# A change to a kernel

A Trainium2 kernel in Tile. Each change is traced through the code before it is run; then its result is given, and at the end why.

## The inputs

From the reference program:

~~~python
D_MODEL = 2048
BATCH = 1
SEQ = 256
DEPTH = 1
DEC_BATCH = 8
DEC_SEQ = 4
PAST_LEN = 2048
PAGE_SIZE = 128
HEAD_DIM = 64
D_RWKV = D_MODEL // 2
N_HEADS = D_RWKV // HEAD_DIM
RANK_W = 64
RANK_A = 64
RANK_G = 160
D_SHIFT = 3 * D_RWKV + RANK_W + RANK_A + RANK_G
D_POOL = D_MODEL // 2
POOL_WINDOWS = (2, 4, 8, 16)
N_POOL_GROUPS = len(POOL_WINDOWS)
POOL_GROUP = D_POOL // N_POOL_GROUPS
POOL_HIST = max(POOL_WINDOWS) - 1
D_IN = D_SHIFT + D_POOL + 2 * D_MODEL
D_FF = 5632
CONV_W = 3
NORM_EPS = 1e-6
GN_EPS = 64e-5
kernel_name = 'rwkv7_pool_gated_hybrid_step'
_first_inputs = setup_inputs
_narrow_inputs = setup_inputs
~~~

The reference program's inputs, by name, type and shape:

~~~text
x_prompt: float32 [1, 256, 2048]
x_sample: float32 [8, 4, 2048]
state_shift: float32 [1, 8, 1, 3360]
state_wkv: float32 [1, 8, 16, 64, 64]
state_pool: float32 [1, 8, 15, 1024]
state_conv: float32 [1, 8, 2, 5632]
norm_pre_mix: float32 [1, 2048]
w_in: float32 [1, 2048, 8480]
mu_shift: float32 [1, 3360]
w0: float32 [1, 1024]
w2: float32 [1, 64, 1024]
a0: float32 [1, 1024]
a2: float32 [1, 64, 1024]
g2: float32 [1, 160, 1024]
k_k: float32 [1, 1024]
k_a: float32 [1, 1024]
r_k: float32 [1, 16, 64]
lnx_w: float32 [1, 1024]
lnx_b: float32 [1, 1024]
w_branch_a: float32 [1, 1024, 2048]
pool_w: float32 [1, 4, 256, 256]
pool_scale: float32 [1, 1024]
w_branch_b: float32 [1, 1024, 2048]
w_out: float32 [1, 2048, 2048]
norm_post_mix: float32 [1, 2048]
norm_pre_ffn: float32 [1, 2048]
w_ffn_in: float32 [1, 2048, 11264]
conv_w: float32 [1, 3, 5632]
conv_b: float32 [1, 5632]
w_ffn_out: float32 [1, 5632, 2048]
norm_post_ffn: float32 [1, 2048]
~~~

## The kernel

This version passes the check below. Parts that the changes do not touch are left out, as marked.

~~~python
import math
from contextlib import ExitStack
import numpy as np
import concourse.bass as bass
import concourse.tile as tile
from concourse import mybir
from concourse._compat import with_exitstack
F32 = mybir.dt.float32
F32R = mybir.dt.float32r
AF = mybir.ActivationFunctionType
ALU = mybir.AluOpType
AX = mybir.AxisListType
PSUM = bass.MemoryType.PSUM
DRAM = bass.MemoryType.DRAM
P = 128
D = 2048
KD = D // P
TP = 256
NB = 8
NS = 4
N = TP + NB * NS
DR = 1024
DP = 1024
DFF = 5632
NF = DFF // P
C = 64
NCH = TP // C
# ... lines 28 to 31 left out
HIST = 15
EPS = 1e-6
GN_EPS = 64e-5
DCY = -0.5 * math.exp(-0.5)
# ... lines 36 to 44 stand in the diff
    ("rkv", 1), ("pool", 1), ("rkv", 1), ("b", 16), ("rkv", 1), ("gate", 6), ("rkv", 1), ("gate", 10), ("ga", 15),
)
THIRDS = ((0, 16), (16, 16), (32, 12))
VEC = {}
_o = 0
for _n, _w in (
    ("g1", 16), ("mu", NZ), ("w0", 8), ("a0", 8), ("kk", 8), ("ka", 8), ("rk", 8), ("lw", 8), ("lb", 8),
    ("psc", 8), ("g2", 16), ("g3", 16), ("cw0", NF), ("cw1", NF), ("cw2", NF), ("cb", NF), ("g4", 16),
# ... lines 53 to 58 left out
for _n, _w in (
    ("ident", 128), ("ones", 128), ("bones", 128), ("gmask", 128), ("smask", 64), ("bmask", 8),
    ("scan", TP), ("inv0", 256), ("icnt", 16), ("eps", 1), ("gneps", 1), ("urow", 1),
# ... lines 62 to 73 left out
    same = (p[:, None] // 64 == p[None, :] // 64).astype(np.float32)
# ... lines 75 to 92 left out
def hybrid_step(ctx: ExitStack, tc: tile.TileContext, t):
    nc = tc.nc
    act, dve, pool, pe = nc.scalar, nc.vector, nc.gpsimd, nc.tensor
    cst = ctx.enter_context(tc.tile_pool(name="cst", bufs=1))
    wp = ctx.enter_context(tc.tile_pool(name="wp", bufs=3))
    xp = ctx.enter_context(tc.tile_pool(name="xp", bufs=1))
    psa = ctx.enter_context(tc.tile_pool(name="psa", bufs=3, space=PSUM))
    psb = ctx.enter_context(tc.tile_pool(name="psb", bufs=3, space=PSUM))
    psg = ctx.enter_context(tc.tile_pool(name="psg", bufs=2, space=PSUM))
# ... lines 102 to 109 left out
    def add_together(aps, nk=KD):
        us = [[] for _ in aps]
        for k0 in range(0, nk, 4):
            for a, u in zip(aps, us):
                u.append(len(units))
                units.append((a[:, k0:k0 + 4, :], 4))
        return us
    w_in = t["w_in"]
    seq_lo = add_together([w_in[24], w_in[25], t["w_g1"], w_in[26], w_in[27]])
    seq_pool, seq_pw, seq_rkv, seq_zgb, seq_bb, seq_zga = {}, {}, seq_lo[3:], [], [], []
    for kind, n in ORDER:
        for _ in range(n):
            if kind == "rkv":
                first = len(seq_rkv)
                seq_rkv += [add_units(w_in[26 + i], KD) for i in range(first, first + 6 - first % 6)]
            elif kind == "pool":
                for q, m in enumerate(PORDER):
                    seq_pool[m] = add_units(w_in[m], KD)
                    if q % 2 == 0 and q:
                        seq_pw[PORDER[q - 1] // 2] = add_units(t["pool_w"][:, 4 * (PORDER[q - 1] // 2):][:, :4], 4)
                seq_zga.append(add_units(w_in[50], KD))
                seq_pw[PORDER[-1] // 2] = add_units(t["pool_w"][:, 4 * (PORDER[-1] // 2):][:, :4], 4)
            elif kind == "b":
                seq_bb.append(add_units(t["w_branch_b"][len(seq_bb)], 8))
            elif kind == "gate":
                seq_zgb.append(add_units(w_in[8 + len(seq_zgb)], KD))
            else:
                seq_zga.append(add_units(w_in[50 + len(seq_zga)], KD))
    seq_ba = add_together([t["w_branch_a"][j] for j in range(BT)], 8)
    seq_ba += [add_units(t["w_branch_a"][j], 8) for j in range(BT, 16)]
    seq_out = [add_units(t["w_out"][j], KD) for j in range(16)]
    wf = t["w_ffn_in"]
    seq_ffn = []
# ... lines 143 to 155 stand in the diff
            if i in (4, 4 + 5, 4 + 10):
                x_load((i - 4) // 5 + 1)
            ap, nk = units[i]
            m = ap.shape[2]
            w = wp.tile([P, UK, P], F32, tag="raw", name="raw", bufs=7)
            if i:
                nc.sync.dma_start(out=w[:, :nk, :m], in_=ap)
            raw[i] = w
            cursor["load"] += 1
    def split_to(u):
        while cursor["split"] <= min(u, len(units) - 1):
            i = cursor["split"]
            load_to(i)
# ... lines 169 to 176 stand in the diff
            parts[i] = (hi, lo)
            cursor["split"] += 1
    later, lanes = [], []
    def defer(fn, slots=1):
        later.append([slots, fn])
# ... lines 182 to 184 left out
    class Lane:
        def __init__(self):
            self.todo, self.wait, self.until = [], 0, None
            lanes.append(self)
        def step(self):
# ... lines 190 to 207 left out
    def advance(half=False):
        if half:
            lane2.step()
            return
        for e in later:
            e[0] -= 1
        while later and later[0][0] <= 0:
            later.pop(0)[1]()
        for lane in lanes:
            lane.step()
    def drain_side():
        drain_later()
        while any(lane.todo for lane in lanes):
            for lane in lanes:
                lane.step()
    lane1, lane2, lane3 = Lane(), Lane(), Lane()
    def three(ps, hi, lo, xh, xl, start, stop):
        pe.matmul(ps, hi, xh, start=start, stop=False)
# ... lines 226 to 233 stand in the diff
        m, nk = units[u][0].shape[2], units[u][1]
        for j in range(nk):
            three(ps[:m, :N], hi[:, j, :m], lo[:, j, :m], xh[k + j], xl[k + j], k + j == 0, k + j == n - 1)
            if j % 4 == 3 or j == nk - 1:
                advance()
            elif j % 4 == 1:
                advance(True)
        return k + nk
    def dense(us, xh, xl):
        ps = psa.tile([P, 512], F32, tag="acc", name="acc")
        n = sum(units[u][1] for u in us)
        k = 0
        for u in us:
            k = dense_unit(ps, u, xh, xl, k, n)
        return ps
    def dense_together(uss, xh, xl, pools):
        pss = [p.tile([P, 512], F32, tag=tag, name="acc") for p, tag in pools]
# ... lines 251 to 256 stand in the diff
    xe = ExitStack()
    xr_p = xe.enter_context(tc.tile_pool(name="xr", bufs=1, side="right"))
    nc.scalar.dma_start(out=vec, in_=t["vec"])
# ... lines 260 to 264 left out
    def x_load(q):
        xq = xr_p.tile([P, 4, N], F32, name=f"xr{q}")
        xr.extend(xq[:, i] for i in range(4))
        if q == 0:
            load_to(0)
# ... lines 270 to 272 left out
            load_to(1)
# ... lines 274 to 277 left out
    load_to(15)
    def v_(name, i, n=1):
        return vec[:, VEC[name] + i:VEC[name] + i + n]
    def c_(name):
# ... lines 282 to 291 stand in the diff
    def exact_parts(h, l, src, held=False):
        i = act.copy(out=h, in_=src)
        if held:
            pin(i)
        dve.tensor_tensor(l, src, h.bitcast(F32), op=ALU.subtract)
    def rstd_of(sums, name, where):
        ps = psb.tile([P, 512], F32, tag="s", name="ps_rstd")
        for i, a in enumerate(sums):
            pe.matmul(ps[:, :N], ones, a, start=i == 0, stop=i == len(sums) - 1)
        r = where.tile([P, N], F32, tag=f"rstd_{name}", name=f"rstd_{name}")
        act.activation(out=r, in_=ps[:, :N], func=AF.Sqrt, scale=1.0 / D, bias=c_("eps"))
        dve.reciprocal(r, r)
        return r
    TC = N // 3
    def rstd_spread(sums, where, between=()):
        ps = psb.tile([P, 3, 2], F32, tag="s", name="ps_sum")
        for i, a in enumerate(sums):
            for c in range(3):
                pin(pe.matmul(ps[0:TC, c], a[:, c * TC:(c + 1) * TC], ones[:, 0:2],
                              start=i == 0 and c == 0, stop=i == len(sums) - 1 and c == 2))
            if i < len(between):
                between[i]()
        q = where.tile([TC, 3, 1], F32, tag="rq", name="rq")
        pin(act.activation(out=q, in_=ps[0:TC, :, 0:1], func=AF.Sqrt, scale=1.0 / D, bias=c_("eps")[0:TC]))
        pin(dve.reciprocal(q, q))
        dg = where.tile([TC, 3, TC], F32, tag="dg", name="dg")
        pin(dve.tensor_tensor(
            dg, ident[0:TC, 0:TC].unsqueeze(1).to_broadcast([TC, 3, TC]), q.to_broadcast([TC, 3, TC]), op=ALU.mult
        ))
        pr = psb.tile([P, 512], F32, tag="s", name="ps_spread")
        pin(pe.matmul(pr[:, :N], ones[0:TC], dg.rearrange("p c t -> p (c t)"), start=True, stop=True))
        return pr[:, :N]
    acc = cst.tile([P, N], F32, tag="acc1", name="acc1")
    xh, xl = [None] * KD, [None] * KD
    norms = {}
    def first_parts(k):
        xh[k], xl[k] = scaled_parts(k, xr[k], v_("g1", k))
    def first_squares(k):
# ... lines 330 to 332 left out
        sq = xr_p.tile([P, N], F32, tag="sq", name="sq", bufs=3)
        act.activation(out=sq, in_=xr[k], func=AF.Square)
        pool.tensor_tensor(acc, acc, sq, op=ALU.add)
# ... lines 336 to 355 left out
    pss = dense_together(seq_lo, xh, xl, [(psb, "s"), (psg, "g"), (psg, "g"), (psa, "acc"), (psa, "acc")])
# ... lines 357 to 368 left out
    def shift_mix(z, ps, m, out, then=None):
# ... lines 370 to 394 left out
    def then_g(z):
        act.activation(out=z, in_=z, func=AF.Tanh, scale=0.5)
        dve.tensor_scalar(z, z, 0.5, 0.5, op0=ALU.mult, op1=ALU.add)
# ... lines 398 to 400 left out
    def then_g1():
        then_g(zg1)
        act.copy(out=zg1_s, in_=zg1)
        dve.tensor_tensor(zg1_s[32:64], zg1[32:64], zg1_s[32:64].bitcast(F32), op=ALU.subtract)
    pool.memset(sh_out[:, 26, :], 0.0)
    shift_mix(24, pss[0], P, zwa, then_wa)
    shift_mix(25, pss[1], P, zg0, then_g0)
    drain_later()
    shift_mix(26, pss[2], 96, zg1, then_g1)
    xe.close()
    pe2, pe3 = ExitStack(), ExitStack()
    kp = pe2.enter_context(tc.tile_pool(name="kp", bufs=1, side="right"))
    G = 2
    W2 = [P, G, N]
    NC2 = NCH * G
    HALF = (slice(0, 64), slice(64, 128))
    VR = (slice(0, 32), slice(64, 96))
    UR = (slice(32, 64), slice(96, 128))
    def arow(par, blk):
        o = (64 if par == 0 else 0) + 32 * blk
# ... lines 421 to 426 stand in the diff
        kkr = kp.tile(W2, F32, tag="t2", name="kkr")
        sq = kp.tile(W2, F32, tag="t3", name="sq")
        for i in range(G):
            pin(act.activation(out=kkr[:, i], in_=kx[:, i], func=AF.Copy, scale=v_("kk", p0 + i)))
        act.activation(out=sq, in_=kkr, func=AF.Square)
# ... lines 432 to 437 left out
        for i in range(G):
            m = p0 + i
            for dst, h, row in ((thw, HALF[0], 0), (tha, HALF[1], 1)):
                ps = psb.tile([P, 512], F32, tag="s", name="ps_w")
                ms = slice(i * P, (i + 1) * P)
                three(ps[:, :N], lo_h[h, ms], lo_l[h, ms], zwa_h[h], zwa_l[h], True, True)
                act.activation(out=dst[:, i], in_=ps[:, :N], func=AF.Tanh, scale=0.5, bias=der[:, row, m:m + 1])
        ps = psb.tile([P, NC2 + G, 2], F32, tag="s", name="ps_n")
        for i, par in heads:
            h, o = HALF[par], HALF[1 - par]
            for c in range(NCH):
# ... lines 449 to 456 stand in the diff
        dve.reciprocal(wr[:, :NC2], wr[:, :NC2])
        for par in range(2):
            dve.tensor_scalar(wr[UR[par], NC2:], ps[UR[par], NC2:, 0:1], 1e-24, None, op0=ALU.max)
            dve.reciprocal(wr[UR[par], NC2:], wr[UR[par], NC2:])
        yield
        ld = thw
        dve.tensor_scalar(ld, thw, DCY, DCY, op0=ALU.mult, op1=ALU.add)
        cum = kp.tile(W2, F32, tag="t3", name="cum")
        for i in range(G):
            dve.tensor_tensor_scan(cum[:, i, :TP], c_("scan"), ld[:, i, :TP], 0.0, op0=ALU.mult, op1=ALU.add)
        pool.tensor_copy(cum[:, :, TP:TP + NB], ld[:, :, TP:TP + NB])
        for s in range(1, NS):
            o = TP + s * NB
            pool.tensor_tensor(cum[:, :, o:o + NB], cum[:, :, o - NB:o], ld[:, :, o:o + NB], op=ALU.add)
# ... lines 471 to 476 left out
        act.activation(out=eN, in_=cum, func=AF.Exp, scale=-1.0)
# ... lines 478 to 480 left out
        pool.tensor_copy(dch, eP[:, :, C - 1:TP:C])
        pool.tensor_copy(dsm, eP[:, :, N - NB:])
        kq = kp.tile(W2, F32, tag="t5", name="kq")
        for i in range(G):
            m = p0 + i
            dve.tensor_scalar(
                kq[:, i], tha[:, i], der[:, 2, m:m + 1], der[:, 3, m:m + 1], op0=ALU.mult, op1=ALU.add
# ... lines 488 to 493 left out
        AR = (k2[0] if g % 2 else kp).tile([P, 2, G, N], F32, tag="AR", name="AR")
# ... lines 495 to 500 left out
        KB = kp.tile([P, NCH, G, 2, C], F32, tag="KB", name="KB")
        KBs = kp.tile([P, G, 2, 32], F32, tag="KBs", name="KBs")
# ... lines 503 to 506 left out
        for eng, src, flip in ((dve, kq, 0), (pool, bb, 1)):
            for par in range(2):
                h, slot = HALF[par], par ^ flip
                eng.tensor_tensor(
                    KB[h, :, :, slot, :].rearrange("p c g t -> p g c t"),
                    src[h, :, :TP].rearrange("p g (c t) -> p g c t", c=NCH),
                    eN[h, :, :TP].rearrange("p g (c t) -> p g c t", c=NCH),
                    op=ALU.mult,
                )
        for slot, src in enumerate((kq, bb)):
            pool.tensor_tensor(KBs[:, :, slot, :], src[:, :, TP:], eN[:, :, TP:], op=ALU.mult)
        ready[g] = (vv, AR, KB, KBs, wr, dch, dsm)
# ... lines 519 to 523 left out
        for i in range(G):
            ps = psb.tile([P, 512], F32, tag="s", name="ps_b")
            pe.matmul(ps[:, :N], bones_r, rh[:, i], start=True, stop=False)
            pe.matmul(ps[:, :N], bones_r, rl[:, i], start=False, stop=True)
            dve.tensor_tensor(bv[:, i], ps[:, :N], vv[:, i], op=ALU.mult)
            act.activation(out=bv[:, i], in_=bv[:, i], func=AF.Identity, bias=v_("lb", p0 + i))
            bvs[g, i] = bv[:, i]
    arms = []
# ... lines 532 to 538 stand in the diff
        Gm = kp.tile([P, 2, NC2, 2 * C], F32, tag="Gm", name="Gm")
        gm = c_("gmask").unsqueeze(1).to_broadcast([P, 2 * G, 2 * C])
        for c2 in range(0, NCH, 2):
# ... lines 542 to 555 stand in the diff
        dA = drm.tile([32, 32, 32], F32, tag="dA", name="dA")
        dW = drm.tile([32, 32, 32], F32, tag="dW", name="dW")
        for par in range(2):
            o = HALF[1 - par]
            pool.tensor_tensor(
                Gm[o, par, :, C:], Gm[o, par, :, C:], wr[o, :NC2].to_broadcast([64, NC2, C]), op=ALU.mult
            )
            for blk in range(2):
                q = par * 16 + blk * 8
                pool.dma_start(
                    out=dA[q:q + 8].rearrange("q i t -> i q t"), in_=Gm[arow(par, blk), par, :, C + 32 * blk:C + 32 * blk + 32]
                )
        BK = kp.tile([P, NC2, 2 * C], F32, tag="BK", name="BK")
        for c2 in range(0, NCH, 2):
            ps = psb.tile([P, 512], F32, tag="s", name="ps_t")
            for j in range(4):
                c, i = c2 + j // 2, j % 2
                pe.transpose(ps[:, j * P:(j + 1) * P], KB[:, c, i].rearrange("p s t -> p (s t)"), ident)
            act.copy(out=BK[:, c2 * G:(c2 + 2) * G].rearrange("p a t -> p (a t)"), in_=ps)
        yield 2
        UV = kp.tile([P, NC2, 2, C], F32, tag="UV", name="UV")
        UV0 = kp.tile([P, G, C], F32, tag="UV0", name="UV0")
        ps = psb.tile([P, 512], F32, tag="s", name="ps_v")
        for c in range(NCH):
            for i, par in heads:
                h = HALF[par]
                o = (c * G + i) * C
                pe.matmul(ps[h, o:o + C], vv[h, i, c * C:(c + 1) * C], ident[h, h], start=True, stop=True)
        for par in range(2):
# ... lines 585 to 592 stand in the diff
        Ab = kp.tile([P, 32, 32], F32, tag="Ab", name="Ab")
        for rg in range(4):
            nc.sync.dma_start(out=Ab[rg::4], in_=dA)
        S0 = kp.tile([P, G, NB, C], F32, tag="S0", name="S0")
        nc.sync.dma_start(out=S0, in_=t["st_wkv"][:, p0:p0 + G])
        def inverse():
            yield 2 * IWAIT
            pin(dve.memset(Ab.rearrange("p a b -> p (a b)")[:, 0:1024:33], 1.0))
            wt = kp.tile([P, 2, 8, 32], F32, tag="inv", name="wt")
            Wb, tmp = wt[:, 0], wt[:, 1]
            dve.tensor_copy(Wb, c_("inv0").rearrange("p (a b) -> p a b", a=8))
            work = 0
            for tt in range(1, 32):
                n = tt + 1
                dve.tensor_tensor(
                    tmp[:, :, :n], Wb[:, :, :n], Ab[:, :n, tt].unsqueeze(1).to_broadcast([P, 8, n]), op=ALU.mult
# ... lines 609 to 617 stand in the diff
        yield from inverse()
        low = kp.tile([P, 2, G * P], F32, tag="Ab", name="low")
        g2a, g2b = low[:, 0], low[0:96, 1]
        nc.sync.dma_start(out=g2a, in_=t["g2a"][:, gc])
        nc.sync.dma_start(out=g2b, in_=t["g2b"][:, gc])
        W = kp.tile([P, NC2, C], F32, tag="W", name="W")
        pool.memset(W, 0.0)
        for par in range(2):
# ... lines 626 to 631 left out
        if g == 0:
            arms.append(k2[0].tile([P, G, NB * (C + 1)], F32, tag="arm", name="arm"))
            pool.memset(arms[0], 0.0)
        arm = arms[0]
        Yt = k2[0].tile([P, NC2 + G, C], F32, tag="Yt", name="Yt")
        def sample():
            for i in range(G):
                pool.tensor_copy(
                    arm[:, i].rearrange("p (b x) -> p b x", b=NB)[:, :, 0:2 * NS * NB]
                    .rearrange("p b (a s e) -> p b a s e", a=2, e=NB)[:, :, :, :, 0],
                    AR[:, :, i, TP:].rearrange("p a (s b) -> p b a s", b=NB),
                )
            KBd = kp.tile([P, G, 2, 32], F32, tag="X", name="KBd", bufs=2)
            for i in range(G):
                pool.tensor_tensor(
                    KBd[:, i].rearrange("p s (t b) -> p (s t) b", b=NB),
                    KBs[:, i].rearrange("p s (t b) -> p (s t) b", b=NB),
# ... lines 649 to 680 stand in the diff
                )
            yield
            UVs = kp.tile([P, G, C], F32, tag="UVs", name="UVs")
            for s in range(NS + 1):
                psl = psb.tile([P, G, C], F32, tag="s", name="ps_sl")
                src = UVs if s else UV0
                for i, par in heads:
                    h = HALF[par]
                    pin(pe.matmul(psl[h, i], Gs[h, i], src[h, i], start=True, stop=True))
                if s < NS:
                    dve.scalar_tensor_tensor(UVs, psl, c_("urow"), UV0, op0=ALU.mult, op1=ALU.add)
                else:
                    dve.tensor_tensor(Yt[:, NC2:], psl, Xs, op=ALU.add)
                yield
            uxs = []
            for i in range(G):
                ux = k2[0].tile([P, NB, C], F32, tag="ux", name="ux", bufs=2)
                pool.tensor_tensor(
                    ux, UVs[:, i].unsqueeze(1).to_broadcast([P, NB, C]),
                    c_("bmask").unsqueeze(2).to_broadcast([P, NB, C]), op=ALU.mult,
                )
                uxs.append(ux)
            yield
# ... lines 704 to 721 stand in the diff
            pin(dve.transpose(out=Td[arow(par, 0)], in_=W[arow(par, 0), :, 0:32]))
        yield 3
        ps = psb.tile([P, 512], F32, tag="s", name="ps_q")
        for a in range(NC2):
            for par in range(2):
                r0, r1 = arow(par, 0), arow(par, 1)
                pin(pe.matmul(
                    ps[r1, a * 32:(a + 1) * 32], Gm[r0, par, a, C + 32:], Td[r0, a, :], start=True, stop=True,
                    tile_position=(r0.start, r1.start),
                ))
        for par in range(2):
            r1 = arow(par, 1)
            act.copy(out=QT[r1].rearrange("p a b -> p (a b)"), in_=ps[r1, 0:NC2 * 32])
        yield 3
        ps = psb.tile([P, 512], F32, tag="s", name="ps_w12")
        for a in range(NC2):
            for par in range(2):
                r0, r1 = arow(par, 0), arow(par, 1)
                pe.matmul(
                    ps[r0, a * 32:(a + 1) * 32], QT[r1, a, :], W[r1, a, 32:64], start=True, stop=True,
                    tile_position=(r1.start, r0.start),
                )
        for par in range(2):
# ... lines 745 to 748 left out
        def chain():
            S = None
            for c in range(NCH):
# ... lines 752 to 760 left out
                X = kp.tile([P, G, C], F32, tag="X", name="X", bufs=2)
                act.copy(out=X.rearrange("p g v -> p (g v)"), in_=psx[:, :G * C])
                yield
                psu = psb.tile([P, 512], F32, tag="s", name="ps_u")
                for i, par in heads:
                    o = HALF[1 - par]
                    pe.matmul(psu[o, i * C:(i + 1) * C], W[o, c * G + i, :], X[o, i, :], start=True, stop=True)
                for par in range(2):
                    o = HALF[1 - par]
                    dve.tensor_tensor(
                        UV[o, c * G:(c + 1) * G, par, :], psu[o, :G * C].rearrange("p (g v) -> p g v", v=C),
                        wr[o, c * G:(c + 1) * G].to_broadcast([64, G, C]), op=ALU.mult,
                    )
                yield
                pss = psb.tile([P, 512], F32, tag="s", name="ps_s")
                for i, par in heads:
                    pe.matmul(pss[HALF[par], i * C:(i + 1) * C], BK[:, c * G + i, par * C:(par + 1) * C], UV[:, c * G + i, par, :], start=True, stop=True)
                Sn = kp.tile([P, G, C], F32, tag="S", name="S", bufs=2)
                dec = dch[:, :, c:c + 1].to_broadcast([P, G, C])
                pv = pss[:, :G * C].rearrange("p (g v) -> p g v", v=C)
                if c:
                    dve.tensor_tensor(Sn, S, pv, op=ALU.add)
                    dve.tensor_tensor(Sn, Sn, dec, op=ALU.mult)
# ... lines 784 to 798 stand in the diff
            state.append(S)
        run = [chain(), smp]
        while run:
            for e in list(run):
                try:
                    next(e)
# ... lines 805 to 807 left out
        S = state[0]
        pool.dma_start(out=t["o_pwkv"][:, p0:p0 + G, :], in_=S)
# ... lines 810 to 812 left out
        pin(act.copy(out=gb_s, in_=g2b))
        dve.tensor_tensor(gb_s[64:96], g2b[64:96], gb_s[64:96].bitcast(F32), op=ALU.subtract)
        def finish():
            NY = NC2 + G
            st = kp.tile([P, NY, 1], F32, tag="st", name="st")
            dve.tensor_reduce(out=st, in_=Yt, op=ALU.add, axis=AX.X)
            dve.tensor_scalar(st, st, 1.0 / C, None, op0=ALU.mult)
            dve.tensor_tensor(Yt, Yt, st.to_broadcast([P, NY, C]), op=ALU.subtract)
            q2 = kp.tile([P, NY, C], F32, tag="BK", name="q2")
            act.activation(out=q2, in_=Yt, func=AF.Square)
            yield
            dve.tensor_reduce(out=st, in_=q2, op=ALU.add, axis=AX.X)
            act.activation(out=st, in_=st, func=AF.Sqrt, scale=1.0 / C, bias=c_("gneps"))
            dve.reciprocal(st, st)
            dve.tensor_tensor(Yt, Yt, st.to_broadcast([P, NY, C]), op=ALU.mult)
            yield 2
            Yc = k2[0].tile(W2, F32, tag="Yc", name="Yc")
            for i in range(G):
                m = p0 + i
# ... lines 832 to 842 stand in the diff
                m = p0 + i
                ms = slice(i * P, (i + 1) * P)
                ps = psb.tile([P, 512], F32, tag="s", name="ps_gate")
                three(ps[:, :N], ga_h[:, ms], ga_l[:, ms], zg0_h, zg0_l, True, False)
# ... lines 847 to 851 left out
        lane3.todo.append(finish())
    bones_r = zp_.tile([P, P], F32R, name="bones_r")
    act.copy(out=bones_r, in_=c_("bones"))
# ... lines 855 to 857 left out
    def rkv(g):
        lora = kp.tile([P, G * P], F32, tag="lora", name="lora")
        nc.sync.dma_start(out=lora, in_=t["lora"][:, G * g * P:G * (g + 1) * P])
        tl = {n: kp.tile(W2, F32, tag=n, name=n, bufs=2) for n in ("rr", "kx", "vv")}
        for zi, n in enumerate(("rr", "kx", "vv")):
            for i in range(G):
                ps = pss[3 + i] if g == 0 and zi == 0 else dense(seq_rkv[g * 6 + zi * 2 + i], xh, xl)
# ... lines 865 to 911 left out
    def pool_product(gi):
        u = seq_pw[gi][0]
        hi, lo = take(u)
        for b in range(2):
            m = 2 * gi + b
            ps = psa.tile([P, 512], F32, tag="acc", name="acc")
# ... lines 918 to 924 left out
    def pooling(_):
# ... lines 926 to 933 left out
        k2.append(pe3.enter_context(tc.tile_pool(name="k2", bufs=1)))
    def product_b(j):
        ps = dense(seq_bb[j], [y[0] for y in yb], [y[1] for y in yb])
        bj = ga_p.tile([P, N], F32, tag="th", name="bj")
        act.copy(out=bj, in_=ps[:, :N])
        pool.dma_start(out=mB[j], in_=bj)
    def tanh_gate(us, then):
        ps = dense(us, xh, xl)
# ... lines 942 to 965 left out
        for _ in range(n):
# ... lines 967 to 970 left out
    pba = [p.tile([P, 512], F32, tag=tag, name="acc") for p, tag in [(psa, "acc")] * 3 + [(psg, "g")] * 2]
# ... lines 972 to 976 left out
    ep = ctx.enter_context(tc.tile_pool(name="ep", bufs=1, side="right"))
# ... lines 978 to 981 left out
    def fetch(j):
        if j < 16:
# ... lines 984 to 987 left out
            tin.append((a, b))
    for j in range(FA):
        fetch(j)
    for j in range(16):
# ... lines 992 to 998 left out
        dve.scalar_tensor_tensor(th, th, 1.0, ps[:, :N], op0=ALU.add, op1=ALU.mult)
        pool.tensor_tensor(th, th, mb, op=ALU.add)
        h, l = scaled_parts(j, th, 0.5, mp)
        mh.append(h)
        ml.append(l)
    ye.close()
    hp = ctx.enter_context(tc.tile_pool(name="hp", bufs=1))
    ch = hp.tile([P, NF, 2 * NB], F32, tag="ch", name="ch")
    hc = hp.tile([P, NF, 2 * NB], F32, tag="hc", name="hc")
    cout = hp.tile([P, NF, 2 + 2 * NB], F32, tag="cout", name="cout")
    pool.dma_start(out=ch, in_=t["st_conv"])
    pool.tensor_tensor(hc, ch, v_("cw0", 0, NF).unsqueeze(2).to_broadcast([P, NF, 2 * NB]), op=ALU.mult)
    pool.tensor_tensor(
# ... lines 1012 to 1017 stand in the diff
        pool.dma_start(out=xq, in_=t["xT"][:, 4 * q:4 * q + 4, :])
        x2 += [xq[:, i] for i in range(4)]
        x2q.append(xq)
    def square(src, name="sq"):
        sq = ep.tile([P, N], F32, tag="sq", name=name, bufs=3)
        act.activation(out=sq, in_=src, func=AF.Square)
        return sq
    warm = ep.tile([P, 1], F32, tag="warm", name="warm")
# ... lines 1026 to 1031 stand in the diff
        o = oq[:, j % 4]
        if j == 0:
            act.activation(out=acc2, in_=ps[:, :N], func=AF.Square)
        else:
            sq = square(ps[:, :N])
            if j < 15:
                dve.tensor_tensor(acc2, acc2, sq, op=ALU.add)
# ... lines 1039 to 1054 stand in the diff
        else:
            sq = square(x2[k])
            dve.tensor_tensor(acc3, acc3, sq, op=ALU.add)
    def second():
        for k in range(4, KD):
# ... lines 1060 to 1069 stand in the diff
    lane1.todo.append(second())
    fp = ctx.enter_context(tc.tile_pool(name="fp", bufs=1))
    def gate_part(f, ps):
        gt = fp.tile([P, N], F32, tag="gt", name="gt", bufs=2)
        cv = fp.tile([P, N], F32, tag="cv", name="cv", bufs=3)
        dve.tensor_tensor(gt, ps[:, :N], rst3, op=ALU.mult)
        act.activation(out=cv, in_=gt, func=AF.Identity, scale=v_("cw2", f), bias=v_("cb", f))
        def conv():
            pool.tensor_copy(cout[:, f, 0:2], gt[:, TP - 2:TP])
            pool.tensor_copy(cout[:, f, 2:], gt[:, N - 2 * NB:])
            for w, s in ((v_("cw1", f), 1), (v_("cw0", f), 2)):
                b = s * NB
                dve.scalar_tensor_tensor(cv[:, s:TP], gt[:, 0:TP - s], w, cv[:, s:TP], op0=ALU.mult, op1=ALU.add)
                dve.scalar_tensor_tensor(cv[:, TP + b:], gt[:, TP:N - b], w, cv[:, TP + b:], op0=ALU.mult, op1=ALU.add)
            dve.tensor_tensor(cv[:, TP:TP + 2 * NB], cv[:, TP:TP + 2 * NB], hc[:, f, :], op=ALU.add)
# ... lines 1085 to 1088 left out
    def up_part(cv, ps):
# ... lines 1090 to 1092 left out
        act.copy(out=h, in_=cv)
        defer(lambda: dve.tensor_tensor(l, cv, h.bitcast(F32), op=ALU.subtract), 1)
        return h, l
    f_sb, fq = [None] * 16, []
    acc4 = ep.tile([P, N], F32, tag="accn", name="acc4")
    for third, (f0, nf) in enumerate(THIRDS):
# ... lines 1099 to 1108 stand in the diff
                drain_later()
                ahl.append(up_part(cv, pss[2 * fi + 1]))
            else:
                cv = gate_part(f0 + fi, dense(ins[fi][0], xh, xl))
                ahl.append(up_part(cv, dense(ins[fi][1], xh, xl)))
        ah, al = [a[0] for a in ahl], [a[1] for a in ahl]
        drain_later()
        if third == len(THIRDS) - 1:
            tc.keep_in_program_order(act.activation(out=warm, in_=c_("eps"), func=AF.Sqrt))
        for j in range(16):
            ps = dense(outs[j], ah, al)
            if third == 0:
                if j % 4 == 0:
                    fq.append(ep.tile([P, 4, N], F32, tag=f"f{j // 4}", name=f"f{j // 4}"))
                f_sb[j] = fq[-1][:, j % 4]
                act.copy(out=f_sb[j], in_=ps[:, :N])
            else:
                dve.tensor_tensor(f_sb[j], f_sb[j], ps[:, :N], op=ALU.add)
            if third == len(THIRDS) - 1:
                if j == 0:
                    act.activation(out=acc4, in_=f_sb[j], func=AF.Square)
                else:
                    sq = square(f_sb[j])
                    if j < 15:
                        pool.tensor_tensor(acc4, acc4, sq, op=ALU.add)
# ... lines 1134 to 1163 stand in the diff
    "o_pwkv": (P, 8, C),
    "o_swkv": (P, 8, NB, C),
    "o_ppool": (P, 8, HIST),
    "o_spool": (P, 8, HIST * NB),
    "o_conv": (P, NF, 2 + 2 * NB),
# ... lines 1169 to 1177 left out
def layout(inputs):
# ... lines 1179 to 1182 left out
    out["xT"] = x.T.reshape(KD, P, N).transpose(1, 0, 2)
# ... lines 1184 to 1208 left out
    for name, src in (("w0", "w0"), ("a0", "a0"), ("kk", "k_k"), ("ka", "k_a"), ("lw", "lnx_w"), ("lb", "lnx_b"),
                      ("psc", "pool_scale"), ("g2", "norm_post_mix"), ("g3", "norm_pre_ffn"), ("cb", "conv_b"),
                      ("g4", "norm_post_ffn")):
# ... lines 1212 to 1258 left out
~~~

## The check

Each version is built for the chip and then run in the instruction-level simulator with its race detector on. The run must end, and the outputs must be finite and agree with the reference within bounds. A version can fail by a data race, a semaphore race, a deadlock, NaN or inf, wrong values, a read of memory that it has not written, or a refusal by the build. The simulator fills memory that was never written with NaN and refuses most reads of bytes that still belong to an earlier tile. Tile gives a tile its slot at its first write; tiles of one tag take their slots in the order in which the code first writes them, while other ready work may be reordered; a deadlock over slots is found when the kernel is built.

## Change 1, to the kernel above

~~~diff
--- before.py
+++ after.py
@@ -36,9 +36,10 @@
 UK = 4
 AHEAD = 3
 FA = 2
+TOG = 3
 BT = 5
 IWAIT = 3
-IWORK = 300
+IWORK = 370
 STEP = 3
 WWAIT = 6
 ORDER = (
@@ -143,13 +144,14 @@
     for f0, nf in THIRDS:
         ins = []
         if f0 == 0:
-            u = add_together([wf[0], wf[NF], wf[1], wf[NF + 1]])
-            ins = [(u[0], u[1]), (u[2], u[3])]
+            u = add_together([wf[f + o] for f in range(TOG) for o in (0, NF)])
+            ins = [(u[2 * f], u[2 * f + 1]) for f in range(TOG)]
         ins += [(add_units(wf[f], KD), add_units(wf[NF + f], KD)) for f in range(f0 + len(ins), f0 + nf)]
         outs = [add_units(t["w_ffn_out"][j][:, f0:f0 + nf, :], nf) for j in range(16)]
         seq_ffn.append((ins, outs))
     raw, parts = {}, {}
     cursor = {"load": 0, "split": 0}
+    late_pool, look = [], [3]
     def load_to(u):
         while cursor["load"] <= min(u, len(units) - 1):
             i = cursor["load"]
@@ -169,8 +171,9 @@
             ap, nk = units[i]
             m = ap.shape[2]
             w = raw.pop(i)
-            hi = wp.tile([P, UK, P], F32R, tag="whi", name="whi", bufs=4)
-            lo = wp.tile([P, UK, P], F32R, tag="wlo", name="wlo", bufs=4)
+            where = late_pool[0] if late_pool and i % 2 else wp
+            hi = where.tile([P, UK, P], F32R, tag="whi", name="whi", bufs=4)
+            lo = where.tile([P, UK, P], F32R, tag="wlo", name="wlo", bufs=4)
             for a, b in ((0, 4),) if i == 0 else ((0, nk),):
                 act.copy(out=hi[:, a:b, :m], in_=w[:, a:b, :m])
                 dve.tensor_tensor(lo[:, a:b, :m], w[:, a:b, :m], hi[:, a:b, :m].bitcast(F32), op=ALU.subtract)
@@ -226,8 +229,8 @@
         pe.matmul(ps, hi, xl, start=False, stop=False)
         pe.matmul(ps, lo, xh, start=False, stop=stop)
     def take(u):
-        split_to(u + 3)
-        load_to(u + 9)
+        split_to(u + look[0])
+        load_to(u + look[0] + 6)
         return parts.pop(u)
     def dense_unit(ps, u, xh, xl, k, n):
         hi, lo = take(u)
@@ -251,6 +254,21 @@
         for c in range(len(uss[0])):
             for ps, us in zip(pss, uss):
                 dense_unit(ps, us[c], xh, xl, 4 * c, KD)
+        return pss
+    def dense_by_k(uss, xh, xl, pools):
+        pss = [p.tile([P, 512], F32, tag=tag, name="acc") for p, tag in pools]
+        for c in range(len(uss[0])):
+            w = []
+            step = 2 if c else 1
+            for j0 in range(0, 4, step):
+                for i, (ps, us) in enumerate(zip(pss, uss)):
+                    if j0 == 0:
+                        w.append(take(us[c]))
+                    for j in range(j0, j0 + step):
+                        k = 4 * c + j
+                        three(ps[:, :N], w[i][0][:, j], w[i][1][:, j], xh[k], xl[k], k == 0, k == KD - 1)
+                    if j0 + step == 4:
+                        advance()
         return pss
     vec = cst.tile([P, NVEC], F32, name="vec")
     con = cst.tile([P, NCON], F32, name="con")
@@ -282,10 +300,10 @@
         o, w = CON[name]
         return con[:, o:o + w]
     ident, ones = c_("ident"), c_("ones")
-    last = [None]
+    last, last_hi = [None], [None]
     def scaled_parts(k, src, scale, where=xp):
         h, l = (where.tile([P, N], F32R, tag=f"x{p}{k}", name=f"x{p}{k}") for p in "hl")
-        act.activation(out=h, in_=src, func=AF.Copy, scale=scale)
+        last_hi[0] = act.activation(out=h, in_=src, func=AF.Copy, scale=scale)
         last[0] = dve.scalar_tensor_tensor(l, src, scale, h.bitcast(F32), op0=ALU.mult, op1=ALU.subtract)
         return h, l
     pin = tc.keep_in_program_order
@@ -421,6 +439,8 @@
         return slice(o, o + 32)
     WQ = pool
     heads = [(i, par) for i in range(G) for par in range(2)]
+    def side(i, par):
+        return par ^ (i % 2)
     ready, past, k2 = {}, set(), []
     def front(g, rr, kx, vv, lora):
         p0 = G * g
@@ -449,8 +469,9 @@
                 pe.matmul(ps[o, c * G + i], sq[h, i, c * C:(c + 1) * C], ones[h, 0:2], start=True, stop=True)
         for i, par in heads:
             h = HALF[par]
-            pe.matmul(ps[UR[par], NC2 + i], sq[h, i, TP:], ones[h, 0:2], start=True, stop=True,
-                      tile_position=(h.start, UR[par].start))
+            r = UR[side(i, par)]
+            pe.matmul(ps[r, NC2 + i], sq[h, i, TP:], ones[h, 0:2], start=True, stop=True,
+                      tile_position=(h.start, r.start))
         wr = kp.tile([P, NC2 + G, 1], F32, tag="wr", name="wr", bufs=2)
         pool.memset(wr[:, NC2:], 1.0)
         dve.tensor_scalar(wr[:, :NC2], ps[:, :NC2, 0:1], 1e-24, None, op0=ALU.max)
@@ -532,7 +553,7 @@
     bvs = {}
     def late(g):
         yield lambda: g in ready
-        yield 4
+        yield 4 if g else 9
         p0 = G * g
         gc = slice(p0 * P, (p0 + G) * P)
         vv, AR, KB, KBs, wr, dch, dsm = ready[g]
@@ -542,14 +563,13 @@
             pss = [psg.tile([P, 2 * G, 2 * C], F32, tag="g", name="ps_g") for _ in range(2)]
             for dc in range(2):
                 c = c2 + dc
-                for i, par in heads:
-                    h = HALF[par]
-                    pin(pe.matmul(
-                        pss[par][:, dc * G + i, :],
-                        KB[h, c, i, :, :].rearrange("p s t -> p (s t)"),
-                        AR[h, :, i, c * C:(c + 1) * C],
-                        start=True, stop=True,
-                    ))
+                for i in range(G):
+                    for par, slot in ((0, 0), (1, 1), (0, 1), (1, 0)):
+                        h = HALF[par]
+                        pin(pe.matmul(
+                            pss[par][HALF[slot], dc * G + i, :], KB[h, c, i, slot, :], AR[h, :, i, c * C:(c + 1) * C],
+                            start=True, stop=True,
+                        ))
             for par in range(2):
                 dve.tensor_tensor(Gm[:, par, c2 * G:(c2 + 2) * G], pss[par], gm, op=ALU.mult)
             yield 2
@@ -585,8 +605,8 @@
             act.copy(out=UV[HALF[par], :, par, :], in_=ps[HALF[par]].rearrange("p (a v) -> p a v", v=C))
         psv = psb.tile([P, G, C], F32, tag="s", name="ps_sv")
         for i, par in heads:
-            h = HALF[par]
-            pe.matmul(psv[VR[par], i], vv[h, i, TP:], ident[h, h], start=True, stop=True, tile_position=(h.start, VR[par].start))
+            h, r = HALF[par], VR[side(i, par)]
+            pe.matmul(psv[r, i], vv[h, i, TP:], ident[h, h], start=True, stop=True, tile_position=(h.start, r.start))
         for par in range(2):
             act.copy(out=UV0[VR[par]], in_=psv[VR[par]])
         yield 3
@@ -609,9 +629,9 @@
                 )
                 dve.tensor_reduce(out=Wb[:, :, tt], in_=tmp[:, :, :n], op=ALU.add, axis=AX.X)
                 work += 120 + 16 * n
-                if work > IWORK:
-                    work = 0
-                    yield
+                if work >= IWORK:
+                    yield work // IWORK
+                    work %= IWORK
             WQ.dma_start(
                 out=dW.rearrange("q (r i) t -> (q r) (i t)", r=4), in_=Wb.rearrange("p i t -> p (i t)")
             )
@@ -649,32 +669,32 @@
                     dsm[:, i].unsqueeze(1).to_broadcast([P, 2 * NS, NB]), op=ALU.mult,
                 )
             yield
-            ps = psb.tile([P, 3, G, C], F32, tag="s", name="ps_sg")
+            pst = [psg.tile([P, 3, C], F32, tag="g", name="ps_sg") for _ in range(G)]
             for i, par in heads:
-                h = HALF[par]
-                pin(pe.matmul(ps[h, 0, i], KBs[h, i].rearrange("p s t -> p (s t)"), AR[h, :, i, TP:], start=True, stop=True))
+                h, q = HALF[par], HALF[side(i, par)]
+                pin(pe.matmul(pst[i][q, 0], KBs[h, i].rearrange("p s t -> p (s t)"), AR[h, :, i, TP:], start=True, stop=True))
             for i, par in heads:
-                h = HALF[par]
-                pin(pe.matmul(ps[h, 1, i], KBd[h, i].rearrange("p s t -> p (s t)"), ident[h, h], start=True, stop=True))
-            for i in range(G):
-                for b in range(NB):
-                    for par in range(2):
-                        h = HALF[par]
-                        pin(pe.matmul(ps[h, 2, i], arm[h, i, b * C:(b + 1) * C], S0[h, i, b, :], start=b == 0, stop=b == NB - 1))
+                h, q = HALF[par], HALF[side(i, par)]
+                pin(pe.matmul(pst[i][q, 1], KBd[h, i].rearrange("p s t -> p (s t)"), ident[h, h], start=True, stop=True))
+            for b in range(NB):
+                for i, par in heads:
+                    h, q = HALF[par], HALF[side(i, par)]
+                    pin(pe.matmul(pst[i][q, 2], arm[h, i, b * C:(b + 1) * C], S0[h, i, b, :], start=b == 0, stop=b == NB - 1))
             past.add(g)
             yield
             Gs = kp.tile([P, G, 2 * 32], F32, tag="Gs", name="Gs")
             BKs = kp.tile([P, G, C], F32, tag="BKs", name="BKs")
             Xs = kp.tile([P, G, C], F32, tag="Xs", name="Xs")
-            pin(act.copy(out=Xs, in_=ps[:, 2]))
+            for i in range(G):
+                pin(act.copy(out=Xs[:, i], in_=pst[i][:, 2]))
             for i in range(G):
                 dve.scalar_tensor_tensor(
-                    Gs[:, i], ps[:, 0, i], wr[:, NC2 + i], c_("smask"), op0=ALU.mult, op1=ALU.mult
+                    Gs[:, i], pst[i][:, 0], wr[:, NC2 + i], c_("smask"), op0=ALU.mult, op1=ALU.mult
                 )
             for r in UR:
                 act.copy(out=UV0[r], in_=Xs[r])
             for i in range(G):
-                act.activation(out=BKs[:, i], in_=ps[:, 1, i], func=AF.Copy, scale=wr[:, NC2 + i])
+                act.activation(out=BKs[:, i], in_=pst[i][:, 1], func=AF.Copy, scale=wr[:, NC2 + i])
             for i in range(G):
                 pool.tensor_tensor(
                     S0[:, i], S0[:, i], dsm[:, i].unsqueeze(2).to_broadcast([P, NB, C]), op=ALU.mult
@@ -704,18 +724,17 @@
             yield
             psts = []
             for i in range(G):
-                pst = psb.tile([P, NB, C], F32, tag="s", name="ps_st")
-                for par in range(2):
-                    h = HALF[par]
-                    pin(pe.matmul(pst[h], BKs[h, i], uxs[i][h], start=True, stop=True))
-                psts.append(pst)
+                psts.append(psb.tile([P, NB, C], F32, tag="s", name="ps_st"))
+            for i, par in heads:
+                h, q = HALF[par], HALF[side(i, par)]
+                pin(pe.matmul(psts[i][h], BKs[q, i], uxs[i][q], start=True, stop=True))
             for i in range(G):
                 dve.tensor_tensor(S0[:, i], S0[:, i], psts[i], op=ALU.add)
                 pool.dma_start(out=t["o_swkv"][:, p0 + i], in_=S0[:, i])
             yield
         smp = sample()
         next(smp)
-        yield 2 * WWAIT + (0 if g else 16)
+        yield 2 * WWAIT + (0 if g else 11)
         tq = kp.tile([P, 2, NC2, 32], F32, tag="inv", name="tq")
         Td, QT = tq[:, 0], tq[:, 1]
         for par in range(2):
@@ -784,15 +803,18 @@
                 else:
                     dve.tensor_tensor(Sn, pv, dec, op=ALU.mult)
                 psy = psb.tile([P, 512], F32, tag="s", name="ps_y")
+                for i, par in heads:
+                    pe.matmul(
+                        psy[HALF[side(i, par)], i * C:(i + 1) * C], Gm[:, par, c * G + i, 0:C], UV[:, c * G + i, par, :],
+                        start=i == 0, stop=c == 0 and i == G - 1,
+                    )
                 if c:
                     for i, par in heads:
                         h = HALF[par]
-                        pe.matmul(psy[h, i * C:(i + 1) * C], AR[h, 0, i, c * C:(c + 1) * C], S[h, i, :], start=i == 0, stop=False)
-                for i, par in heads:
-                    pe.matmul(
-                        psy[HALF[par], i * C:(i + 1) * C], Gm[:, par, c * G + i, 0:C], UV[:, c * G + i, par, :],
-                        start=c == 0 and i == 0, stop=i == G - 1,
-                    )
+                        pe.matmul(
+                            psy[HALF[side(i, par)], i * C:(i + 1) * C], AR[h, 0, i, c * C:(c + 1) * C], S[h, i, :],
+                            start=False, stop=i == G - 1,
+                        )
                 S = Sn
                 yield
                 pin(act.copy(out=Yt[:, c * G:(c + 1) * G].rearrange("p g v -> p (g v)"), in_=psy[:, :G * C]))
@@ -832,11 +854,11 @@
                 ps = psb.tile([P, 512], F32, tag="s", name="ps_yt")
                 for c in range(NCH):
                     for par in range(2):
-                        h = HALF[par]
-                        pe.matmul(ps[h, c * C:(c + 1) * C], Yt[h, c * G + i, :], ident[h, h], start=True, stop=True)
+                        h, q = HALF[par], HALF[side(i, par)]
+                        pe.matmul(ps[h, c * C:(c + 1) * C], Yt[q, c * G + i, :], ident[q, q], start=True, stop=True)
                 for par in range(2):
-                    h, r = HALF[par], slice(64 * par, 64 * par + 32)
-                    pe.matmul(ps[h, TP:N], Yt[r, NC2 + i, :], ident[r, r], start=True, stop=True, tile_position=(h.start, h.start))
+                    h, r = HALF[par], VR[side(i, par)]
+                    pe.matmul(ps[h, TP:N], Yt[r, NC2 + i, :], ident[r, r], start=True, stop=True, tile_position=(r.start, h.start))
                 dve.scalar_tensor_tensor(Yc[:, i], ps[:, :N], v_("lw", m), bvs.pop((g, i)), op0=ALU.mult, op1=ALU.add)
             yield
             for i in range(G):
@@ -1012,6 +1034,7 @@
         ch[:, :, NB:], ch[:, :, NB:], v_("cw1", 0, NF).unsqueeze(2).to_broadcast([P, NF, NB]), op=ALU.mult
     )
     pool.tensor_tensor(hc[:, :, :NB], hc[:, :, :NB], ch[:, :, NB:], op=ALU.add)
+    wp2 = ctx.enter_context(tc.tile_pool(name="wp2", bufs=4))
     x2, x2q, og = [], [], []
     for q in range(4):
         xq = ep.tile([P, 4, N], F32, tag=f"x2{q}", name=f"x2{q}")
@@ -1026,6 +1049,9 @@
     tc.keep_in_program_order(act.activation(out=warm, in_=c_("eps"), func=AF.Sqrt))
     acc2 = ep.tile([P, N], F32, tag="accn", name="acc2")
     for j in range(16):
+        if j == 14:
+            look[0] = 2 * TOG
+            late_pool.append(wp2)
         ps = dense(seq_out[j], mh, ml)
         if j % 4 == 0:
             oq = ep.tile([P, 4, N], F32, tag=f"f{j // 4}", name=f"og{j // 4}")
@@ -1039,16 +1065,17 @@
         act.activation(out=o, in_=ps[:, :N], func=AF.Copy, scale=v_("g2", j))
         og.append(o)
     me.close()
-    rst2 = rstd_of([acc2, sq], "post", ep)
+    rst2 = rstd_spread([acc2, sq], ep)
     acc3 = ep.tile([P, N], F32, tag="accn3", name="acc3")
     xh, xl = [None] * KD, [None] * KD
-    paced = {}
+    paced, ends = {}, []
     def second_parts(k):
-        with tc.issue_after(paced[k - AHEAD]) if k >= AHEAD else ExitStack():
+        with tc.issue_after(paced[k - AHEAD] if k >= AHEAD else ends[0]) if k else ExitStack():
             dve.tensor_tensor(og[k], og[k], rst2, op=ALU.mult)
-        (dve if k < 2 or k % 4 == 0 else pool).tensor_tensor(x2[k], x2[k], og[k], op=ALU.add)
+        a = (dve if k < 2 or k % 4 == 0 else pool).tensor_tensor(x2[k], x2[k], og[k], op=ALU.add)
         xh[k], xl[k] = scaled_parts(k, x2[k], v_("g3", k))
         paced[k] = last[0].ins
+        ends[:] = [a.ins]
     def second_squares(k):
         if k == 0:
             act.activation(out=acc3, in_=x2[0], func=AF.Square)
@@ -1060,10 +1087,10 @@
             second_parts(k)
             if k % 2:
                 yield
-        for k in range(KD):
-            second_squares(k)
-            if k % 4 == 3:
-                yield
+        with tc.issue_after(last[0].ins), tc.issue_after(last_hi[0].ins):
+            for k in range(KD):
+                second_squares(k)
+        yield
         norms["ffn"] = rstd_of([acc3], "ffn", ep)
     for k in range(4):
         second_parts(k)
@@ -1099,10 +1126,12 @@
         ins, outs = seq_ffn[third]
         ahl = []
         for fi in range(nf):
-            if third == 0 and fi < 2:
+            if third == 0 and fi < TOG:
                 if fi == 0:
-                    uss = [u for pair in ins[:2] for u in pair]
-                    pss = dense_together(uss, xh, xl, [(psa, "acc")] * 2 + [(psg, "g")] * 2)
+                    uss = [u for pair in ins[:TOG] for u in pair]
+                    pss = dense_by_k(uss, xh, xl, [(psa, "acc")] * 3 + [(psg, "g")] * 2 + [(psb, "s")])
+                    look[0] = 3
+                    late_pool.clear()
                     drain_side()
                     rst3 = norms["ffn"]
                 cv = gate_part(f0 + fi, pss[2 * fi])
@@ -1134,30 +1163,35 @@
                 if j < 15:
                     act.activation(out=f_sb[j], in_=f_sb[j], func=AF.Copy, scale=v_("g4", j))
     pool.dma_start(out=t["o_conv"], in_=cout)
-    banks = [(psg, "g"), (psg, "g"), (psa, "acc"), (psa, "acc"), (psb, "s"), (psa, "acc"), (psg, "g"), (psg, "g")]
+    on_pe = {0: psg, 1: psg, 2: psa, 4: psa, 5: psa, 8: psb, 9: psg, 14: psg, 15: psa}
+    on_dve = (11, 12, 13)
+    tags = {id(psg): "g", id(psa): "acc", id(psb): "s"}
     sums = {}
     def residual(*js):
         for j in js:
-            p, tag = banks[j // 4 * 2 + j % 4]
-            sums[j] = p.tile([P, 512], F32, tag=tag, name="ps_y")
+            sums[j] = on_pe[j].tile([P, 512], F32, tag=tags[id(on_pe[j])], name="ps_y")
             pin(pe.matmul(sums[j][:, :N], ident, x2[j], start=True, stop=False))
-    rst4 = rstd_spread([acc4, sq], ep, [lambda: residual(0, 1), lambda: residual(4)])
+    def store(j, n=1):
+        nc.sync.dma_start(out=t["o_y"][:, j:j + n, :], in_=fq[j // 4][:, j % 4:j % 4 + n])
+    rst4 = rstd_spread([acc4, sq], ep, [lambda: residual(0, 1), lambda: residual(2, 4)])
     pin(act.activation(out=f_sb[15], in_=f_sb[15], func=AF.Copy, scale=v_("g4", 15)))
     residual(5, 8)
     for q in range(4):
         pin(dve.tensor_tensor(fq[q], fq[q], rst4.unsqueeze(1).to_broadcast([P, 4, N]), op=ALU.mult))
-        for i in range(2):
-            j = 4 * q + i
+    for j in range(16):
+        if j in on_pe:
             if j not in sums:
                 residual(j)
             pin(pe.matmul(sums[j][:, :N], ident, f_sb[j], start=False, stop=True))
             pin(act.copy(out=f_sb[j], in_=sums[j][:, :N]))
-        nc.sync.dma_start(out=t["o_y"][:, 4 * q:4 * q + 2, :], in_=fq[q][:, 0:2])
-        for i in range(2, 4):
-            j = 4 * q + i
-            eng = pool if i == 2 or q == 0 else dve
-            pin(eng.tensor_tensor(f_sb[j], f_sb[j], x2[j], op=ALU.add))
-            nc.sync.dma_start(out=t["o_y"][:, j, :], in_=f_sb[j])
+        else:
+            pin((dve if j in on_dve else pool).tensor_tensor(f_sb[j], f_sb[j], x2[j], op=ALU.add))
+        for k in {2: (9,), 5: (14,), 8: (15,)}.get(j, ()):
+            residual(k)
+        if j in (1, 5, 9, 15):
+            store(j - 1, 2)
+        elif j not in (0, 4, 8, 14):
+            store(j)
 _OUTS = {
     "o_y": (P, KD, N),
     "o_shift": (P, NZ, 1 + NB),
~~~

### Trace

1. Hunks in order.
- Constants: `TOG = 3`, `IWORK` 370.
- FFN units: six weights interleaved in place of four.
- `split_to` and `take`: odd units take `whi`/`wlo` from `wp2` once `late_pool` is set; lookahead becomes `look[0]`.
- `dense_by_k`: six accumulators, six weight units held per `c`.
- `scaled_parts` records `last_hi`.
- `side(i, par)` moves the output rows of `ps_n`, `ps_sv`, `ps_sg`, `ps_y` and the input rows of `ps_st`, `ps_yt`.
- Yield counts in `late` and `inverse` change.
- `ps_g` matmuls are split into 64-row halves.
- `ps_sg` becomes two `psg` tiles [P,3,64].
- `psy`: the `Gm` matmuls go first.
- `wp2` is opened after `hp`; `look` becomes 6 at `j == 14`.
- `rst2` comes from `rstd_spread` (PSUM, tag "s"); new `issue_after` edges.
- Tail: new bank map, adds and stores.

2. Do the `side` moves keep writer and reader rows together? For i=1, `side` is 1-par.
- `ps_n` writes `UR[side]` in column `NC2 + i`. Both UR ranges are written for each i, so the readers `ps[UR[par], NC2:]` find written data.
- `wr[:, NC2+i]` scales `pst[i][:, 0]`, whose rows `HALF[side]` hold the same head. `UV0` rows `VR[side]` and `Xs` rows follow the same map.
- `psl` uses `Gs[h, i]`, `src[h, i]` and output `h`, all in the swapped space.
- `psts[i][h]` reads `BKs[q, i]` and `uxs[i][q]` and returns to `h`, matching `S0[:, i]`.
- `ps_yt` reads `Yt[q]` and `VR[side]` and writes `h`. The values match throughout.

3. Do row tiles collide in a bank? The Trainium skill, "PSUM — Partial Sum Buffer", states that TensorE writes from different row tiles of one tiling mode into one bank × quadrant raise a collision.
- `pss[par]` uses row tile `HALF[par]` only.
- `pst[i]`, `psts[i]` and `ps_yt` map each output half to one row tile.
- `ps_n`, `psv` and `psy` now see rows 0 and 64 in one quadrant: heads run (0,0) rows 0→half 0, (0,1) rows 64→half 1, (1,0) rows 0→half 1, (1,1) rows 64→half 0.
- The old code ran the same row sequence 0, 64, 0, 64 into one bank with each half tied to one row tile. The new code puts (0,1) and (1,0) back to back into half 1 from different row tiles.
- The columns are disjoint (`NC2 + i`, `i * C`), so no byte is written twice, but the page's collision holds per bank × quadrant. The printed `ps_q` and `ps_w12` loops do not mix row tiles in a quadrant. This remains a live risk of a bank conflict in `ps_n`, `psv` and `psy`.

4. Written-bits.
- `pst[i][q, 2]`: `start=b == 0` clears bank i on half q; each bank and half holds one open group, and slots 0 and 1 are finished singles whose data stays.
- `psy`: (0,0) starts half 0 and (0,1) starts half 1. Then (1,0) and (1,1) write columns 64:128 with cleared bits and overwrite. The `AR`/`S` matmuls add onto set bits in the same `side` rows. The sums are right.

5. `ps_g` split: `KB[h, c, i, slot, :]` is [64,64] and writes `HALF[slot]`, which equals the old `(s t)` flattening. Both slots are written for both par.

6. Weight slots in `dense_by_k`. Let U be the first FFN unit; each `seq_out[j]` has 4 units, so j=14 starts at U-8.
- The last take with lookahead 3 is U-9, which splits to U-6. From U-5 on, units alternate between `wp` and `wp2`, 4 slots each.
- At c=0, units U..U+5 are live, three per pool. `take(U)` splits to U+6, which fills a fourth slot. `take(U+1)` splits U+7 likewise.
- `take(U+2)` issues the split of U+8, which needs U's slot. U is freed after its j=3 matmuls, which need `xh[0..3]` and the PE passing U+1..U+5 at j=0..2.
- Those `xh` come from `for k in range(4): second_parts(k)`, written before the loop, and the units were split earlier. The slot frees without depending on U+8.
- At c=1, U+6..U+11 each need slots of earlier units only. At c=3 the splits reach U+29 under the same rule.
- `xh[4..]` come from `second()` on `lane1`: six `advance()` calls at the end of c=0 step it, two k per yield, so `xh[4..15]` exist before c=1 reads them, given one step per call. `Lane.step` is left out.
- `raw` has 7 slots with loads 6 ahead of the split, as before.

7. PSUM tag "s" (3 slots). `rstd_spread` takes `ps_sum` and `ps_spread`; the latter lives as `rst2` until `second_parts(15)`.
- The sixth accumulator takes "s" for the whole of `dense_by_k`. `ps_sum` is released after the Sqrt, so `ps_rstd` of `rstd_of([acc3])` has a slot: at most three live.
- `gate_part` needs `rst3` before releasing any accumulator, and `rst3` does not need an accumulator's release.
- `dve.tensor_tensor(og[k], og[k], rst2)` has one PSUM input on VectorE, which is legal.
- In `sample`, both "g" slots are held by `pst` from the matmuls to the next step's copies, which wait on nothing in "g".

8. `issue_after` edges. For k=1, `ends[0]` is the add of k=0, set before use. The squares follow `last` and `last_hi` of k=15. Every edge points backwards in program order, so no cycle forms.

9. `wp2` space: two tags × 4 bufs × 2 KiB = 16 KiB per partition. It opens after `ye.close()`; the total cannot be formed from the printed pools. Pool order is a question: `wp2` opens while `me` is open, and `me.close()` follows. `hp` is opened in the same interval in the old code, so `wp2` adds no new nesting; the side of `mp` is left out.

10. Tail slots.
- "g": 0 and 1, then 9 is first written after j=2 (0 and 1 copied), and 14 after j=5.
- "acc": 2, 4, 5, then 15 after j=8, when 2 is freed. The last FFN accumulator is released by its DVE add.
- "s": `ps_sum`, `ps_spread`, 8. `rst4` is freed after the four multiplies.
- Every j in `on_pe` has `start=True` before `start=False`. The adds for 3, 6, 7, 10 run on pool with SBUF operands only.
- Stores: (0,1), 2, 3, (4,5), 6, 7, (8,9), 10, 11, 12, 13, (14,15) cover all 16, each pair inside one `fq`.

11. `inverse`: `yield work // IWORK` is at least 1 whenever `work >= IWORK`; only pacing changes.

12. Weighing. No fault is certain from the printed lines: values, written-bits, slots and coverage all close. The open risks are the mixed row tiles of step 3 in `ps_n`, `psv` and `psy`, then the 16 KiB of `wp2`. The mixed writes touch disjoint columns, and the skill page states that matmuls start and complete in program order, yet it also records collisions for such pairs, so the risk is not fully closed. The riskiest new slot use, `take(us[c])` with six units live, is closed by `where = late_pool[0] if late_pool and i % 2 else wp`. The forecast is a pass, with a bank conflict as the next most likely result.

Verdict before the run: it passes the check (chance of passing: 62 in 100).

### Result

The version failed with a data race.

~~~text
PsumBankConflict: PSUM bank conflict (core 0): PE WRITE(ps_n_1198) and the earlier PE WRITE(ps_n_1198) both use PSUM bank 5, partitions 96-127, and nothing orders them: the earlier instruction is PE instruction #514 and engine PE is only synchronized with PE instructions through #487. PSUM collision: two Tensor Engine matmuls from different row tiles (stationary operands at SBUF partitions 64 and 0, tiling mode 64x32) write the same PSUM bank quadrant (partitions 96-127 and 96-127) without ordering. The PE array runs different row tiles of one tiling mode concurrently; on trn2 this is NRT error 1004 (PSUM_COLLISION) at 4 or more fp32 columns per matmul and silently wrong sums at 1-2 columns.
Prior Instruction I-1216 :  PE Matmult out=[dt.float32@ps_n_1198_set+1936:[[20, 32], [1, 2]]] in=[dt.float32@con_78_set+71488:[[1115, 64], [1, 2]], dt.float32@sq_1114_set+37120:[[576, 64], [1, 32]]] start_tensor_calc=True stop_tensor_calc=True tile_size=(64, 32) tile_position=(64, 96) 
Current Instruction I-1217 :  PE Matmult out=[dt.float32@ps_n_1198_set+1938:[[20, 32], [1, 2]]] in=[dt.float32@con_78_set+128:[[1115, 64], [1, 2]], dt.float32@sq_1114_set+544:[[576, 64], [1, 32]]] start_tensor_calc=True stop_tensor_calc=True tile_size=(64, 32) tile_position=(0, 96) 
~~~

## Trying a fix

Step 3 found this: current I-1217 is head (1, 0), position (0, 96), and prior I-1216 is head (0, 1), position (64, 96); both write `ps_n` at partitions 96-127, bank 5. `psv` and `psy` repeat it. Full-row operands cure the first two without another bank; `psy` needs its own rows back.

~~~diff
--- before.py
+++ after.py
@@ -471,6 +471,6 @@
             h = HALF[par]
             r = UR[side(i, par)]
-            pe.matmul(ps[r, NC2 + i], sq[h, i, TP:], ones[h, 0:2], start=True, stop=True,
-                      tile_position=(h.start, r.start))
+            pe.matmul(ps[r, NC2 + i], sq[:, i, TP:], c_("bones")[:, h.start:h.start + 2], start=True, stop=True,
+                      tile_position=(0, r.start))
         wr = kp.tile([P, NC2 + G, 1], F32, tag="wr", name="wr", bufs=2)
         pool.memset(wr[:, NC2:], 1.0)
@@ -607,5 +607,5 @@
         for i, par in heads:
             h, r = HALF[par], VR[side(i, par)]
-            pe.matmul(psv[r, i], vv[h, i, TP:], ident[h, h], start=True, stop=True, tile_position=(h.start, r.start))
+            pe.matmul(psv[r, i], vv[:, i, TP:], ident[:, h], start=True, stop=True, tile_position=(0, r.start))
         for par in range(2):
             act.copy(out=UV0[VR[par]], in_=psv[VR[par]])
@@ -806,5 +806,5 @@
                 for i, par in heads:
                     pe.matmul(
-                        psy[HALF[side(i, par)], i * C:(i + 1) * C], Gm[:, par, c * G + i, 0:C], UV[:, c * G + i, par, :],
+                        psy[HALF[par], i * C:(i + 1) * C], Gm[:, par, c * G + i, 0:C], UV[:, c * G + i, par, :],
                         start=i == 0, stop=c == 0 and i == G - 1,
                     )
@@ -813,5 +813,5 @@
                         h = HALF[par]
                         pe.matmul(
-                            psy[HALF[side(i, par)], i * C:(i + 1) * C], AR[h, 0, i, c * C:(c + 1) * C], S[h, i, :],
+                            psy[h, i * C:(i + 1) * C], AR[h, 0, i, c * C:(c + 1) * C], S[h, i, :],
                             start=False, stop=i == G - 1,
                         )
@@ -855,6 +855,6 @@
                 for c in range(NCH):
                     for par in range(2):
-                        h, q = HALF[par], HALF[side(i, par)]
-                        pe.matmul(ps[h, c * C:(c + 1) * C], Yt[q, c * G + i, :], ident[q, q], start=True, stop=True)
+                        h = HALF[par]
+                        pe.matmul(ps[h, c * C:(c + 1) * C], Yt[h, c * G + i, :], ident[h, h], start=True, stop=True)
                 for par in range(2):
                     h, r = HALF[par], VR[side(i, par)]
~~~

`ps_n` and `psv` then use one full row tile, with the other head multiplied by zeros; `bones` is likely block ones, since its definition is left out. Each `psy` half keeps one 64-row tile, and `ps_yt` reads the same rows. The sample rows stay swapped. No slot or byte is added. Open risks are the 128x32 tile shape, swapped 32-row sample reads beside 64-row chunk reads in `ps_yt`, and a hidden fault in `wp2` or slot use. A pass is likelier than not. Chance of passing: 66 in 100.

The patched version passed the check.

The pass confirms that the collision is gone from `ps_n`. The `psv` and `psy` hunks were not run alone, nor was the patched version run on a chip. It cures the fault, giving up 64-row tiles in the sample matmuls of `ps_n` and `psv`, and the swap in `psy` and in the chunk reads of `ps_yt` that follow it. "`psy` needs its own rows back" is too strong: a PSUM tile per `i` in its own bank would also separate the row tiles. That `bones` is block ones was guessed from left-out lines.

## Why change 1 failed

The rule stands in the message and in the Trainium skill, "PSUM — Partial Sum Buffer": different row tiles of one tiling mode must not write one bank × quadrant unordered, and disjoint columns do not help. Before the change, `UR[par]` tied each quadrant to one row tile within this loop.

A chip would be harmed: message and page agree on silently wrong sums for matmuls of one or two fp32 columns, and each of these writes two.

The trace in hindsight. Step 3 found the pair: "The new code puts (0,1) and (1,0) back to back into half 1 from different row tiles." It left this as "a live risk". Step 12 went wrong with "No fault is certain from the printed lines", leaning on disjoint columns and on matmuls that "start and complete in program order". It granted that the risk was not fully closed, yet weighed that order as if it could keep two writes from overlapping. The Trainium skill, "TensorE: Matmul & The Clock Gate", states that different row tiles run concurrently, starting about 4 ns apart. In the printed loop both matmuls read only `sq` and `ones`, both ready before the preceding chunk loop, so nothing puts a wait between them; the conflict was to be ranked first.

Step 3 is to be narrowed for `psy`: only the `AR`/`S` matmuls at `c` > 0 mix row tiles there, since the `Gm` matmuls use all 128 rows. In `ps_n` the pair meets at partitions 96-127, and in `psv` at 64-95.

To carry over. When a change alters the row starts, the output partitions or the order of row-tiled matmuls that write one PSUM bank, list the tiling mode, row start and output quadrant of each in issue order. Two row tiles of one tiling mode on one bank × quadrant with no wait or explicit drain between them are a collision, whatever their columns.
